# A change to a kernel

A Trainium2 kernel in Tile for eight cores. Each change is traced through the code before it is run; then its result is given, and at the end why.

## The inputs

From the reference program:

~~~python
D_MODEL = 1024
BATCH = 1
SEQ = 512
DEPTH = 1
PLE_DIM = 256
EPS = 1e-6
N_HEADS_MLA = 8
QK_NOPE_DIM = 64
QK_ROPE_DIM = 32
QK_HEAD_DIM = QK_NOPE_DIM + QK_ROPE_DIM
V_HEAD_DIM = 64
Q_LORA_RANK = 768
KV_LORA_RANK = 256
MLA_WIDTH = N_HEADS_MLA * V_HEAD_DIM
ROPE_BASE = 10000.0
Q_BLOCK = 128
HYENA_WIDTH = 512
FILTER_EMB_DIM = 33
FILTER_ORDER = 64
DECAY_TARGET = 1e-2
FAST_DECAY_PCT = 0.3
SLOW_DECAY_PCT = 1.5
MIX_WIDTH = MLA_WIDTH + HYENA_WIDTH
IN_PROJ_WIDTH = Q_LORA_RANK + KV_LORA_RANK + QK_ROPE_DIM + 3 * HYENA_WIDTH
D_FF = 2816
kernel_name = "hybrid_mla_hyena_convffn_ple_block"
_first_inputs = setup_float32
_narrow_inputs = setup_float32
~~~

The reference program's inputs, by name, type and shape, before any split over the cores:

~~~text
x: bfloat16 [1, 512, 1024]
p: bfloat16 [1, 1, 512, 256]
norm_mix: bfloat16 [1, 1024]
w_in: bfloat16 [1, 1024, 2592]
short_conv_w: bfloat16 [1, 3, 1536]
short_conv_b: bfloat16 [1, 1536]
q_norm: bfloat16 [1, 768]
w_uq: bfloat16 [1, 768, 768]
kv_norm: bfloat16 [1, 256]
w_ukv: bfloat16 [1, 256, 1024]
qk_norm_q: bfloat16 [1, 96]
qk_norm_k: bfloat16 [1, 96]
filt_w1: bfloat16 [1, 33, 64]
filt_b1: bfloat16 [1, 64]
filt_w2: bfloat16 [1, 64, 64]
filt_b2: bfloat16 [1, 64]
filt_w3: bfloat16 [1, 64, 64]
filt_b3: bfloat16 [1, 64]
filt_w_out: bfloat16 [1, 64, 1024]
filt_freq: bfloat16 [1, 64]
hyena_bias: bfloat16 [1, 512]
out_norm_attn: bfloat16 [1, 512]
out_norm_hyena: bfloat16 [1, 512]
w_out: bfloat16 [1, 1024, 1024]
norm_ffn: bfloat16 [1, 1024]
w_up: bfloat16 [1, 1024, 5632]
ffn_conv_w: bfloat16 [1, 3, 5632]
ffn_conv_b: bfloat16 [1, 5632]
w_down: bfloat16 [1, 2816, 1024]
w_ple: bfloat16 [1, 256, 1024]
w_ple_gate: bfloat16 [1, 1024, 1024]
ple_norm: bfloat16 [1, 1024]
~~~

## The kernel

This version passes the check below. Parts that the changes do not touch are left out, as marked.

~~~python
import math
from contextlib import ExitStack
import numpy as np
import ml_dtypes
import concourse.bass as bass
from concourse import mybir
from concourse.replica_groups import get_cc_xor_peer_info
BF = mybir.dt.bfloat16
F32 = mybir.dt.float32
HF = mybir.dt.float16
AF = mybir.ActivationFunctionType
OP = mybir.AluOpType
AX = mybir.AxisListType
MT = [(0, 128), (128, 128), (256, 96)]
GROUPS = [list(range(8))]
EPS = 1e-6
CORES = ("core_a", "core_b", "hbm")
def input_shard_spec():
    return {
        "p": (None, None, CORES, None),
        "w_uq": (None, None, CORES),
        "w_ukv": (None, None, CORES),
        "w_down": (None, CORES, None),
        "hyena_bias": (None, CORES),
    }
def _consts():
    f32 = np.float32
    pos = np.arange(512, dtype=f32)
    inv_freq = (10000.0 ** (-np.arange(0, 32, 2, dtype=np.float64) / 32)).astype(f32)
    ang = pos[:, None] * inv_freq[None, :]
    cos, sin = np.cos(ang).astype(f32), np.sin(ang).astype(f32)
    rope = np.concatenate([cos, cos, -sin, sin], axis=1)
# ... lines 33 to 39 left out
    dfk = dfk.reshape(4, 128, 2, 512).transpose(1, 0, 2, 3)
    t = np.linspace(0.0, 1.0, 512, dtype=f32)[:, None]
    fb = np.linspace(1e-4, 15, 16, dtype=f32)
    w = (f32(2.0 * math.pi) * pos / f32(512)).astype(f32)
    a2 = (w[:, None] * fb[None, :]).astype(f32)
    z = np.concatenate([t, np.cos(a2), -np.sin(a2)], axis=-1).astype(f32)
    z2 = np.zeros((128, 256), f32)
# ... lines 47 to 49 left out
    deltas = np.abs(np.linspace(hi, lo, 512, dtype=f32))
    dec = np.exp(-t * deltas[None, :]).astype(f32) * f32(2.0 / 1024)
    dec2 = dec.copy()
    dec2[0] = 0.0
# ... lines 54 to 56 left out
def kernel(tc, ins, outs):
    nc = tc.nc
    V, S, G, T, Q = nc.vector, nc.scalar, nc.gpsimd, nc.tensor, nc.sync
# ... lines 60 to 69 left out
    with ExitStack() as es:
        sb = es.enter_context(tc.sbuf_pool(name="sb", bufs=1))
        pp = es.enter_context(tc.psum_pool(name="pp", bufs=1))
        ET = mybir.EngineType
        es.enter_context(tc.manual_schedule(engines={ET.PE, ET.Activation, ET.SP, ET.DVE, ET.Pool}))
        nps = [0]
        def ps(shape, dt=F32, tag="mm", bufs=5):
            nps[0] += 1
            return pp.tile(shape, dt, name=f"ps{nps[0]}", tag=tag, bufs=bufs)
        def pss(shape, dt=F32):
            return ps(shape, dt, tag="px", bufs=2)
        def st(shape, dt, name, tag=None, bufs=1):
            return sb.tile(shape, dt, name=name, tag=tag or name, bufs=bufs)
        def after(a, b, sync=True):
            tc.add_manual_dep(a.ins, b.ins.name, mybir.DependencyInfo(
                mybir.DependencyClass.Sync if sync else mybir.DependencyClass.NoSync, mybir.DependencyReason.DATA), reason="order")
        wm = st([128, 512], BF, "wm")
        V.memset(wm[:], 0.0)
        warm_ps = ps([128, 512], tag="warm", bufs=1)
        def warm(n, cols=512):
            for _ in range(n):
                T.matmul(warm_ps[:, 0:cols], wm[:, 0:128], wm[:, 0:cols], start=True, stop=True)
# ... lines 92 to 96 left out
        S.dma_start(out=ident[:], in_=id_d[:])
        rmix = st([8, 128], BF, "rmix")
        S.dma_start(out=rmix[:], in_=ins["norm_mix"][0].rearrange("(a b) -> a b", b=128))
# ... lines 100 to 105 left out
        fbr = st([4, 128], BF, "fbr")
        for j, nm in enumerate(["filt_b1", "filt_b2", "filt_b3", "filt_freq"]):
            G.dma_start(out=fbr[j:j + 1].rearrange("a (h b) -> a h b", h=2), in_=ins[nm][:, :].unsqueeze(1).broadcast_to([1, 2, 64]))
        G.dma_start(out=gcr[0:6], in_=ins["q_norm"][0].rearrange("(a b) -> a b", b=128))
        G.dma_start(out=gcr[6:8], in_=ins["kv_norm"][0].rearrange("(a b) -> a b", b=128))
# ... lines 111 to 117 left out
        cc = ccx.__enter__()
        G.dma_start(out=grow[:, 0:96], in_=ins["qk_norm_q"][:, :])
        G.dma_start(out=grow[:, 96:192], in_=ins["qk_norm_k"][:, :])
        pexp = st([128, 8], F32, "pexp")
        V.memset(pexp[:, 0:4], -0.5)
        V.memset(pexp[:, 4:8], 0.5)
        epst = st([128, 1], F32, "epst")
        V.memset(epst[:], EPS)
# ... lines 126 to 138 left out
        W = ins["w_in"][0].rearrange("(t p) d -> p t d", p=128)
# ... lines 140 to 174 left out
        U_ = ins["w_up"][0].rearrange("(t p) d -> p t d", p=128)
        def load(out, in_, dep=None):
            d = Q.dma_start(out=out, in_=in_)
            if dep is not None:
                after(d, dep)
        def loads_mid(dep):
            for j in range(3):
                load(wh[:, :, 64 * j:64 * j + 64], W[:, :, ds(pid * 64 + (1056 + 512 * j), 64)], dep if j == 0 else None)
            load(dfk[:, 0], dfk_d[:, 0])
            fo = ins["filt_w_out"][0].rearrange("p (j c) -> p j c", j=2)[:, :, ds(pid * 64, 64)]
# ... lines 185 to 210 left out
            wup_load(0, 0, 2)
        def wup_load(g, a, b, dep=None):
            load(wup[:, g, a:b], U_[:, a:b, ds(pid * 352 + 2816 * g, 352)], dep)
        def loads_late(dep):
            wup_load(0, 2, 4, dep)
            wup_load(1, 0, 4)
            wup_load(0, 4, 8)
        def loads_dn(dep):
            load(wdn[:, 0:2], ins["w_down"][0][0:256].rearrange("(t p) n -> p t n", p=128), dep)
            load(wdn[0:96, 2], ins["w_down"][0][256:352])
        nr = [0]
        def rsqrt(out, x, shape):
# ... lines 223 to 226 left out
            yi = st(shape, I32, f"rsy{k}")
            tf = st(shape, F32, f"rst{k}")
            y = yi[:].bitcast(F32)
            ops = [lambda: V.tensor_scalar(ti[:], x.bitcast(I32), 1, None, op0=OP.logical_shift_right),
                   lambda: V.tensor_scalar(yi[:], ti[:], -1.0, float(0x5F3759DF), op0=OP.mult, op1=OP.add)]
            for it in range(2):
                o = out if it == 1 else y
                ops += [lambda: V.scalar_tensor_tensor(tf[:], y, -0.5, y, op0=OP.mult, op1=OP.mult),
                        lambda: V.tensor_tensor(tf[:], tf[:], x, op=OP.mult),
                        lambda o=o: V.scalar_tensor_tensor(o, tf[:], 1.5, y, op0=OP.add, op1=OP.mult)]
            return ops
        def weave(*lists):
            for k in range(max(len(l) for l in lists)):
                for l in lists:
                    if k < len(l):
                        l[k]()
        def conv3(out, dg, src):
            T.matmul(out(0, 512), dg(1), src(0, 512), start=True, stop=False)
            T.matmul(out(1, 512), dg(0), src(0, 511), start=False, stop=False)
            T.matmul(out(0, 511), dg(2), src(1, 512), start=False, stop=True)
        MAGIC = 12582912.0
        INV2PI = 1.0 / (2.0 * math.pi)
        hcur = [zT]
        fsc = st([128, 4], F32, "fsc")
        h3 = st([128, 256], BF, "h3")
        ftt = [st([128, 256], F32, f"ftt{j}", tag="ftt", bufs=2) for j in range(3)]
        ftm = [st([128, 256], F32, f"ftm{j}", tag="ftm", bufs=1) for j in range(3)]
        fh = [st([128, 256], F32, f"fh{j}") for j in range(2)]
        def filt_a(j):
            pf = ps([128, 256])
            T.matmul(pf[:], fwbd[:, j], hcur[0][:], start=True, stop=True)
            S.activation(ftt[j][:], pf[:], AF.Identity, scale=fsc[:, 3:4], bias=fsc[:, j:j + 1])
        def filt_b(j, E=V):
            first = E.tensor_scalar(ftm[j][:], ftt[j][:], MAGIC, MAGIC, op0=OP.add, op1=OP.subtract)
            E.tensor_tensor(ftt[j][:], ftt[j][:], ftm[j][:], op=OP.subtract)
            return first
        def filt_c(j):
            o = fh[j] if j < 2 else h3
            S.activation(o[:], ftt[j][:], AF.Sin, scale=2.0 * math.pi * (1 - 2e-7))
            hcur[0] = o
        ssx = st([128, 4], F32, "ssx")
        junk = st([128, 1024], BF, "junk", tag="f2k", bufs=8)
        junk2 = st([128, 1024], BF, "junk2", tag="f2k", bufs=8)
        def sq_x(i):
            S.activation(junk[:], x_sb[:, i], AF.Square, accum_out=ssx[:, i:i + 1])
        def sq_xv(i):
            V.scalar_tensor_tensor(junk2[:], x_sb[:, i], 1.0, x_sb[:, i], op0=OP.mult, op1=OP.mult, accum_out=ssx[:, i:i + 1])
        gmix = st([128, 8], F32, "gmix")
        gcf = st([128, 1], F32, "gcf")
        xT = st([128, 8, 512], HF, "xT")
        c_sb = st([128, 2, 256], HF, "c_sb")
        csq = st([128, 2, 256], BF, "csq")
        stt = st([128, 4], F32, "stt")
        ident_f = st([128, 128], F32, "ident_f")
        identh = st([128, 128], HF, "identh")
        gqk = st([128, 192], F32, "gqk")
        fb = st([128, 4], F32, "fb")
        cpar = st([128, 2, 4], F32, "cpar")
        fpar = st([128, 6, 4], F32, "fpar")
        sx = st([128, 4], F32, "sx")
        rx = st([128, 4], F32, "rx")
        sxe = st([128, 4], F32, "sxe")
        rx2 = st([128, 4], F32, "rx2")
        dgx = st([128, 4, 128], HF, "dgx")
        pcs = {}
        pxt_ = {}
        def x_tr(i):
            pxt_[i] = ps([128, 5, 128], BF), ps([128, 3, 128], BF)
            for c in range(8):
                T.transpose(pxt_[i][c // 5][:, c % 5], x_sb[:, i, 128 * c:128 * c + 128], ident[:])
        def x_ev(i):
            V.tensor_tensor(xT[:, 0:5, 128 * i:128 * i + 128], pxt_[i][0][:], gmix[:, 0:5].unsqueeze(2).broadcast_to([128, 5, 128]), op=OP.mult)
            for c in range(5, 8):
                S.activation(xT[:, c, 128 * i:128 * i + 128], pxt_[i][1][:, c - 5], AF.Copy, scale=gmix[:, c:c + 1])
        def x_mm(i):
            h = i // 2
            if i % 2 == 0:
                pcs[h] = ps([128, 2, 128])
            for c in range(8):
                T.matmul(pcs[h][:, i % 2], w0[:, c], xT[:, c, 128 * i:128 * i + 128], start=(c == 0), stop=(c == 7))
        def x_out(h):
            V.tensor_scalar(c_sb[:, h], pcs[h][:].rearrange("p a b -> p (a b)"), gcf[:], None, op0=OP.mult)
        def x_sq(h):
            S.activation(csq[:, h], pcs[h][:].rearrange("p a b -> p (a b)"), AF.Square)
        sqk = st([128, 4, 64], F32, "sqk")
        sqq = st([128, 4, 96], F32, "sqq")
        skp = st([128, 4], F32, "skp")
        ms = st([128, 2, 4], F32, "ms")
        mkv = st([128, 4], F32, "mkv")
        al = st([128, 4], F32, "al")
        mq = st([128, 4], F32, "mq")
        tm0 = st([128, 4], F32, "tm0")
        wmx = st([128, 4], F32, "wmx")
        rxm = st([128, 4], F32, "rxm")
        s3 = st([128, 2, 4], F32, "s3")
        nk = st([128, 4], F32, "nk")
        akn = st([128, 4], F32, "akn")
        akp = st([128, 4], F32, "akp")
        nq = st([128, 4], F32, "nq")
        rqs = st([128, 4], F32, "rqs")
        qk = st([128, 2, 4, 96], HF, "qk")
        vt = st([128, 4, 64], HF, "vt")
        bc = lambda a, n: a.unsqueeze(2).broadcast_to([128, 4, n])
        dgf = st([128, 3, 128], BF, "dgf")
        def dgf_make():
            cn = MT[2][1]
            for k in range(3):
                G.tensor_scalar(dgf[0:cn, k], ident[0:cn], fpar[0:cn, 5, k:k + 1], None, op0=OP.mult)
        warm(7)
        V.tensor_copy(identh[:], ident[:])
        V.tensor_copy(ident_f[:], ident[:])
        sq_x(0)
        x_tr(0)
        pr = pss([128, 8], BF)
        T.transpose(pr[:], rmix[:], ident[0:8, 0:8])
        V.tensor_copy(gmix[:], pr[:])
        x_ev(0)
        x_tr(1)
        x_ev(1)
        x_tr(2)
        x_ev(2)
        sm1 = pss([128, 8])
        T.matmul(sm1[:, 0:4], fbr[:], ident[0:4, 0:4], start=True, stop=True)
        S.activation(fb[:], sm1[:, 0:4], AF.Copy)
        sm1b = pss([128, 8])
        T.matmul(sm1b[:, 0:1], gcr[:], oh[:], start=True, stop=True)
        V.tensor_copy(gcf[:], sm1b[:, 0:1])
        x_mm(0)
        x_mm(1)
        x_out(0)
        x_tr(3)
        x_ev(3)
        for j in range(3):
            for h in range(2):
                G.tensor_copy(fwbd[64 * h:64 * h + 64, j, 64 * h:64 * h + 64], fst[0:64, j])
        s0, s1, s2 = cc.sems
        ag = lambda d, c_, s_: cc.remote_dma_broadcast_einops(d, c_, remote_sem=s_, repeat="R p f -> S p R f")
        i0 = ag(c_all[0][:], c_sb[:, 0], s0)
        V.tensor_scalar(fsc[:, 3:4], fb[:, 3:4], INV2PI, None, op0=OP.mult)
        V.tensor_scalar(fsc[:, 0:3], fb[:, 0:3], fsc[:, 3:4], None, op0=OP.mult)
        x_mm(2)
        x_mm(3)
        sq_x(1)
        x_sq(0)
        x_out(1)
        sq_xv(3)
        i1 = ag(c_all[1][:], c_sb[:, 1], s1)
        rC = st([128, 2, 4, 32], F32, "rC")
        rS = st([128, 2, 4, 32], F32, "rS")
        gkk = st([128, 64], F32, "gkk")
        dgh = st([128, 2, 3, 128], BF, "dgh")
        rope = cf[:].rearrange("p (i f) -> p i f", i=4)
        def rope_tab(a, E):
            gpe = gqk[:, 96 * a + 64:96 * a + 96]
            bq = lambda g, n: g.unsqueeze(1).broadcast_to([128, 4, n])
            E.tensor_tensor(rC[:, a], rope[:, :, 0:32], bq(gpe, 32), op=OP.mult)
            E.tensor_tensor(rS[:, a, :, 0:16], rope[:, :, 32:48], bq(gpe[:, 16:32], 16), op=OP.mult)
            E.tensor_tensor(rS[:, a, :, 16:32], rope[:, :, 48:64], bq(gpe[:, 0:16], 16), op=OP.mult)
        sm2b = ps([128, 512])
        filt_a(0)
        T.matmul(sm2b[:, 16:208], ones_b[0:1, :], grow[:], start=True, stop=True)
        S.activation(gqk[:], sm2b[:, 16:208], AF.Copy)
        x_sq(1)
        sq_x(2)
        fb0 = filt_b(0)
        rope_tab(1, G)
        rope_tab(0, G)
        pkp = pss([128, 4, 32])
        for i in range(4):
            for c in range(8):
                T.matmul(pkp[:, i], xT[:, c, 128 * i:128 * i + 128], wkp[:, c], start=(c == 0), stop=(c == 7))
        sm2 = pss([128, 512])
        for i in range(4):
            T.matmul(sm2[:, i:i + 1], csq[:, i // 2, 128 * (i % 2):128 * (i % 2) + 128], ones_b[:, 0:1], start=True, stop=True)
        kp = st([128, 4, 32], F32, "kp")
        skq = st([128, 4, 32], F32, "skq")
        V.tensor_copy(stt[:], sm2[:, 0:4])
        i2 = ag(st_all[:], stt[:], s2)
        loads_mid(fb0)
        V.tensor_copy(kp[:], pkp[:])
        filt_c(0)
        S.activation(skq[:], pkp[:], AF.Square)
        V.tensor_scalar(sx[:], ssx[:], 1.0 / 1024, EPS, op0=OP.mult, op1=OP.add)
        G.tensor_tensor(rx[:], sx[:], pexp[:, 0:4], op=OP.pow)
        V.reciprocal(rx2[:], sx[:])
        krp = st([128, 4, 32], F32, "krp")
        kra = st([128, 4, 32], F32, "kra")
        krb = st([128, 4, 32], F32, "krb")
        V.tensor_scalar(sxe[:], sx[:], EPS, None, op0=OP.mult)
        cc.wait_inc(s0, i0, acquire=[c_all[0][:]])
        cc.wait_inc(s1, i1, acquire=[c_all[1][:]])
        cc.wait_inc(s2, i2, acquire=[st_all[:]])
        ccx.__exit__(None, None, None)
        warm(4)
        pkv = ps([128, 4, 128])
        pq = ps([128, 4, 96])
        for i in range(4):
            o = 128 * (i % 2)
            for r in range(2):
                T.matmul(pkv[:, i], c_all[i // 2][:, 6 + r, o:o + 128], wukv[:, r], start=(r == 0), stop=(r == 1))
        S.activation(sqk[:], pkv[:, :, 0:64], AF.Square)
        filt_a(1)
        for i in range(4):
            o = 128 * (i % 2)
            for r in range(6):
                T.matmul(pq[:, i], c_all[i // 2][:, r, o:o + 128], wuq[:, r], start=(r == 0), stop=(r == 5))
        sm2c = pss([128, 12])
        for h in range(2):
            T.matmul(sm2c[64 * h:64 * h + 64, 8:12], crow[:, 128:192], ident[0:4, 0:4], start=True, stop=True)
        cpv = st([128, 1], F32, "cpv")
        for j in range(2):
            T.matmul(sm2c[:, 4 * j:4 * j + 4], crow[:, 64 * j:64 * j + 128], ident[0:4, 0:4], start=True, stop=True)
        V.tensor_tensor(ms[:, 1], st_all[:, 6], st_all[:, 7], op=OP.add)
        V.tensor_tensor(kra[:], kp[:], rC[:, 1], op=OP.mult)
        V.scalar_tensor_tensor(mkv[:], ms[:, 1], 1.0 / 256, sxe[:], op0=OP.mult, op1=OP.add)
        V.tensor_tensor(krb[:, :, 0:16], kp[:, :, 16:32], rS[:, 1, :, 0:16], op=OP.mult)
        V.tensor_tensor(wmx[:], mkv[:], rx2[:], op=OP.mult)
        G.tensor_tensor(rxm[:], wmx[:], pexp[:, 4:8], op=OP.pow)
        V.tensor_tensor(krb[:, :, 16:32], kp[:, :, 0:16], rS[:, 1, :, 16:32], op=OP.mult)
        V.tensor_reduce(skp[:], skq[:], axis=AX.X, op=OP.add)
        V.tensor_reduce(s3[:, 1], sqk[:], axis=AX.X, op=OP.add)
        V.tensor_tensor(skp[:], skp[:], rx2[:], op=OP.mult)
        V.tensor_reduce(ms[:, 0], st_all[:, 0:6].rearrange("p r i -> p i r"), axis=AX.X, op=OP.add)
        V.tensor_scalar(skp[:], skp[:], 1.0 / 96, EPS, op0=OP.mult, op1=OP.add)
        V.tensor_tensor(tm0[:], skp[:], mkv[:], op=OP.mult)
        V.scalar_tensor_tensor(mq[:], ms[:, 0], 1.0 / 768, sxe[:], op0=OP.mult, op1=OP.add)
        V.scalar_tensor_tensor(nk[:], s3[:, 1], 1.0 / 96, tm0[:], op0=OP.mult, op1=OP.add)
        V.tensor_tensor(krp[:], kra[:], krb[:], op=OP.add)
        G.tensor_tensor(akn[:], nk[:], pexp[:, 0:4], op=OP.pow)
        V.tensor_scalar(mq[:], mq[:], 96.0 * EPS, None, op0=OP.mult)
        filt_b(1)
        V.tensor_copy(cpar[:].rearrange("p a b -> p (a b)"), sm2c[:, 0:8])
        V.tensor_copy(cpv[:], sm2c[:, 11:12])
        for k in range(3):
            G.tensor_scalar(dgh[:, 0, k], ident[:], cpar[:, 0, k:k + 1], None, op0=OP.mult)
        for k in range(3):
            G.tensor_scalar(dgh[64:128, 1, k, 64:128], ident[64:128, 64:128], cpar[64:128, 1, k:k + 1], None, op0=OP.mult)
        V.tensor_tensor(gkk[:], gqk[:, 0:64], gqk[:, 96:160], op=OP.mult)
        for i in range(2):
            S.activation(dgx[:, i], ident_f[:], AF.Copy, scale=rx[:, i:i + 1])
        filt_c(1)
        for i in range(2, 4):
            S.activation(dgx[:, i], ident_f[:], AF.Copy, scale=rx[:, i:i + 1])
        ph1 = pss([128, 512])
        def ph1_mm(a, b):
            for c in range(a, b):
                T.matmul(ph1[:], wh[:, c, 0:128], xT[:, c], start=(c == 0), stop=(c == 7))
        ph1_mm(0, 4)
        filt_a(2)
        raq = st([128, 4, 32], F32, "raq")
        rbq = st([128, 4, 32], F32, "rbq")
        qpe = pq[:, :, 64:96]
        V.tensor_tensor(raq[:], qpe, rC[:, 0], op=OP.mult)
        V.tensor_tensor(rbq[:, :, 0:16], qpe[:, :, 16:32], rS[:, 0, :, 0:16], op=OP.mult)
        V.tensor_tensor(rbq[:, :, 16:32], qpe[:, :, 0:16], rS[:, 0, :, 16:32], op=OP.mult)
        V.tensor_tensor(qk[:, 0, :, 0:64], pq[:, :, 0:64], gkk[:].unsqueeze(1).broadcast_to([128, 4, 64]), op=OP.mult)
        V.tensor_tensor(qk[:, 0, :, 64:96], raq[:], rbq[:], op=OP.add)
        qkT = st([96, 2, 512], HF, "qkT")
        def qk_tr(a):
            pt_ = ps([96, 512], HF)
            for i in range(4):
                T.transpose(pt_[:, 128 * i:128 * i + 128], qk[:, a, i], identh[:])
            return pt_
        ptq = qk_tr(0)
        S.activation(sqq[:], pq[:], AF.Square)
        S.activation(qkT[:, 0], ptq[:], AF.Copy)
        V.tensor_tensor(akp[:], akn[:], rxm[:], op=OP.mult)
        V.tensor_tensor(qk[:, 1, :, 0:64], pkv[:, :, 0:64], bc(akn[:], 64), op=OP.mult)
        V.tensor_tensor(qk[:, 1, :, 64:96], krp[:], bc(akp[:], 32), op=OP.mult)
        V.tensor_reduce(s3[:, 0], sqq[:], axis=AX.X, op=OP.add)
        V.tensor_tensor(nq[:], s3[:, 0], mq[:], op=OP.add)
        G.tensor_tensor(rqs[:], nq[:], pexp[:, 0:4], op=OP.pow)
        ptk = qk_tr(1)
        u1 = st([128, 512], BF, "u1", tag="b1k", bufs=6)
        u2 = st([128, 512], BF, "u2", tag="b1k", bufs=6)
        ph1_mm(4, 8)
        pbc = ps([128, 512])
        T.matmul(pbc[:], ones_h[:], dgx[:].rearrange("p a b -> p (a b)"), start=True, stop=True)
        rbc = st([128, 512], F32, "rbc", tag="f2k", bufs=8)
        S.activation(rbc[:], pbc[:], AF.Copy)
        V.tensor_copy(qkT[:, 1], ptk[:])
        filt_b(2)
        filt_c(2)
        S.preload_act_table_set("natural_log_exp_and_others")
        S.activation(al[:], mkv[:], AF.Ln)
        S.activation(al[:], al[:], AF.Exp, scale=-0.5)
        for i in range(4):
            S.activation(vt[:, i], pkv[:, i, 64:128], AF.Copy, scale=al[:, i:i + 1])
        mx = st([128, 4], F32, "mx")
        nm = st([128, 4], F32, "nm")
        sm = st([128, 4], F32, "sm")
        rs = st([128, 4], F32, "rs")
        pe_ = st([128, 4, 512], HF, "pe_")
        PT = st([128, 4, 512], HF, "PT")
        ymix = st([128, 512], BF, "ymix")
        pS = []
        def s_mm(i):
            p_ = pss([128, 512]) if i == 3 else ps([128, 512])
            T.matmul(p_[:], qkT[:, 0, 128 * i:128 * i + 128], qkT[:, 1], start=True, stop=True)
            pS.append(p_)
        def s_max(i):
            V.reduce_max(mx[:, i:i + 1], pS[i][:], axis=AX.X)
        def s_nm(i):
            V.tensor_scalar(nm[:, i:i + 1], mx[:, i:i + 1], rqs[:, i:i + 1], -1.0, op0=OP.mult, op1=OP.mult)
        def s_exp(i):
            S.activation(pe_[:, i], pS[i][:], AF.Exp, scale=rqs[:, i:i + 1], bias=nm[:, i:i + 1], accum_out=sm[:, i:i + 1])
        def s_dg(i):
            V.tensor_scalar(dgs[:, i], identh[:], rs[:, i:i + 1], None, op0=OP.mult)
        def p_tr(i):
            pt = ps([128, 4, 128])
            for j in range(4):
                T.matmul(pt[:, j], pe_[:, i, 128 * j:128 * j + 128], dgs[:, i], start=True, stop=True)
            return pt
        def p_ev(i, pt):
            if i % 2 == 0:
                V.tensor_copy(PT[:, :, 128 * i:128 * i + 128], pt[:])
            else:
                S.activation(PT[:, :, 128 * i:128 * i + 128], pt[:], AF.Copy)
        def p_pv(h):
            for j in range(4):
                for e in range(2):
                    i = 2 * h + e
                    T.matmul(pat[h][64 - 64 * e:128 - 64 * e], vt[:, j], PT[:, j, 128 * i:128 * i + 128], start=(j == 0), stop=(j == 3))
        def p_out(h):
            for e in range(2):
                i = 2 * h + e
                S.activation(ymix[64:128, 128 * i:128 * i + 128], pat[h][64 - 64 * e:128 - 64 * e], AF.Copy)
        dgs = st([128, 4, 128], HF, "dgs")
        s_mm(0)
        s_mm(1)
        s_max(0)
        V.tensor_tensor(u1[:], ph1[:], rbc[:], op=OP.mult)
        ph2 = ps([128, 256])
        for c in range(8):
            for h in range(2):
                T.matmul(ph2[64 * h:64 * h + 64], wh[:, c, 128:192], xT[:, c, 256 * h:256 * h + 256], start=(c == 0), stop=(c == 7))
        for h in range(2):
            c_ = slice(256 * h, 256 * h + 256)
            V.tensor_tensor(u2[64:128, c_], ph2[64 * h:64 * h + 64], rbc[64 * h:64 * h + 64, c_], op=OP.mult)
        pv1 = ps([128, 512])
        conv3(lambda a, b: pv1[:, a:b], lambda k: dgh[:, 0, k], lambda a, b: u1[:, a:b])
        phf = pss([128, 4, 2, 64])
        for i in range(4):
            T.matmul(phf[:, i].rearrange("p a b -> p (a b)"), h3[:, 128 * (i % 2):128 * (i % 2) + 128], fwo[:, i // 2], start=True, stop=(i > 0))
            if i == 0:
                T.matmul(phf[:, i, 0], e0[:], hb[:], start=False, stop=True)
        pv2 = ps([128, 256])
        for k in (1, 0, 2):
            for h in range(2):
                a, b = max(256 * h, 1 - k), min(256 * h + 256, 513 - k)
                T.matmul(pv2[64 - 64 * h:128 - 64 * h, a - 256 * h:b - 256 * h], dgh[64:128, 1, k, 64:128], u2[64:128, a + k - 1:b + k - 1],
                         start=(k == 1), stop=(k == 2))
        vh = st([128, 512], F32, "vh", tag="f2k", bufs=8)
        for h in range(2):
            q_ = slice(64 - 64 * h, 128 - 64 * h)
            S.activation(vh[64:128, 256 * h:256 * h + 256], pv2[q_], AF.Identity, bias=cpv[q_])
        s_max(1)
        hd = st([128, 4, 2, 64], F32, "hd", tag="f2k", bufs=8)
        V.tensor_tensor(hd[:], phf[:], dec[:], op=OP.mult)
        hsd = st([128, 2, 4, 64], BF, "hsd")
        G.tensor_tensor(hsd[:, 0], hd[:, :, 0], hd[:, :, 1], op=OP.add)
        G.tensor_tensor(hsd[:, 1], hd[:, :, 0], hd[:, :, 1], op=OP.subtract)
        s_nm(0)
        s_exp(0)
        x0 = st([128, 256], F32, "x0")
        for h in range(2):
            S.activation(x0[64 * h:64 * h + 64], pv1[0:64, 256 * h:256 * h + 256], AF.Identity, bias=cpar[0:64, 0, 3:4])
        s_mm(2)
        s_mm(3)
        pk = pss([128, 2, 4, 64])
        for cs in range(2):
            for kt in range(4):
                for i in range(4):
                    T.matmul(pk[:, cs, kt], dfk[:, i, cs, 128 * kt:128 * kt + 128], hsd[:, cs, i],
                             start=(i == 0), stop=(i == 3))
        uu = st([128, 512], BF, "uu", tag="b1k", bufs=6)
        V.scalar_tensor_tensor(uu[64:128], pv1[64:128], cpar[64:128, 0, 3:4], vh[64:128], op0=OP.add, op1=OP.mult)
        s_nm(1)
        s_exp(1)
        put = ps([128, 4, 64], BF)
        for i in range(4):
            T.transpose(put[:, i], uu[64:128, 128 * i:128 * i + 128], ident[64:128, 64:128])
        s_max(2)
        uT = st([128, 4, 64], BF, "uT")
        V.tensor_copy(uT[:], put[:])
        kk = st([128, 2, 4, 64], F32, "kk")
        S.activation(kk[:], pk[:], AF.Copy)
        s_nm(2)
        s_exp(2)
        s_max(3)
        V.reciprocal(rs[:, 0:2], sm[:, 0:2])
        s_nm(3)
        s_exp(3)
        pu = [ps([128, 4, 64]) for _ in range(2)]
        for cs in range(2):
            for kt in range(4):
                for i in range(4):
                    T.matmul(pu[cs][:, kt], dft[:, i, cs, 128 * kt:128 * kt + 128], uT[:, i],
                             start=(i == 0), stop=(i == 3))
        p1 = st([128, 2, 4, 64], BF, "p1", tag="b1k", bufs=6)
        p2 = st([128, 2, 4, 64], BF, "p2", tag="b1k", bufs=6)
        yf = st([128, 2, 4, 64], BF, "yf", tag="b1k", bufs=6)
        for i in range(2):
            s_dg(i)
        pt0 = p_tr(0)
        pt1 = p_tr(1)
        V.tensor_tensor(p1[:, 0], pu[0][:], kk[:, 0], op=OP.mult)
        S.activation(PT[:, :, 0:128], pt0[:], AF.Copy)
        V.tensor_tensor(p2[:, 0], pu[0][:], kk[:, 1], op=OP.mult)
        V.reciprocal(rs[:, 2:3], sm[:, 2:3])
        V.tensor_tensor(p1[:, 1], pu[1][:], kk[:, 1], op=OP.mult)
        s_dg(2)
        V.tensor_tensor(p2[:, 1], pu[1][:], kk[:, 0], op=OP.mult)
        V.reciprocal(rs[:, 3:4], sm[:, 3:4])
        V.tensor_tensor(yf[:, 0], p1[:, 0], p1[:, 1], op=OP.subtract)
        s_dg(3)
        V.tensor_tensor(yf[:, 1], p2[:, 0], p2[:, 1], op=OP.add)
        pt2 = p_tr(2)
        S.activation(PT[:, :, 128:256], pt1[:], AF.Copy)
        pat = [pss([128, 128]) for _ in range(2)]
        p_pv(0)
        pt3 = p_tr(3)
        py = [ps([128, 256]) for _ in range(2)]
        for cs in range(2):
            for kt in range(4):
                for h in range(2):
                    T.matmul(py[h][64 * h:64 * h + 64], yf[:, cs, kt], dft[:, kt, cs, 256 * h:256 * h + 256],
                             start=(cs == 0 and kt == 0), stop=(cs == 1 and kt == 3))
        p_out(0)
        p_ev(2, pt2)
        p_ev(3, pt3)
        p_pv(1)
        p_out(1)
        sm3 = ps([128, 6, 4])
        for gu in range(2):
            for m, (c0, cn) in enumerate(MT):
                T.matmul(sm3[0:cn, gu * 3 + m], frow[:, gu, c0:c0 + cn], ident[0:4, 0:4], start=True, stop=True)
        ppt = pss([128, 2, 64], BF)
        for j in range(2):
            T.transpose(ppt[:, j], pblk[:, 128 * j:128 * j + 128], ident[0:64, 0:64])
        pT = st([128, 2, 64], BF, "pT")
        fold = st([128, 128], F32, "fold")
        eh = st([128, 512], HF, "eh")
        for h in range(2):
            V.tensor_tensor(ymix[0:64, 256 * h:256 * h + 256], py[h][64 * h:64 * h + 64], x0[64 * h:64 * h + 64], op=OP.mult)
        V.tensor_copy(pT[:], ppt[:])
        par = st([128, 16], F32, "par")
        pr2 = pss([128, 16], BF)
        T.transpose(pr2[:], rows[:], ident[0:16, 0:16])
        V.tensor_copy(par[:], pr2[:])
        for m, (c0, cn) in enumerate(MT):
            V.tensor_copy(fpar[0:cn, m:6:3], sm3[0:cn, m:6:3])
        V.tensor_tensor(fold[:, 0:64], ident_f[:, 0:64], ident_f[:, 64:128], op=OP.add)
        V.tensor_copy(fold[:, 64:128], fold[:, 0:64])
        yb = st([128, 8, 64], BF, "yb")
        fin = st([128, 8, 512], BF, "fin", tag="C8")
        re = st([128, 1], F32, "re")
        gp = st([128, 512], F32, "gp", tag="f2k", bufs=8)
        esq = st([128, 512], F32, "esq", tag="f2k", bufs=8)
        es1 = st([128, 1], F32, "es1")
        with tc.collective(replica_groups=GROUPS, shared_outs=[yb[:]], sems=1) as cc:
            (s0,) = cc.sems
            i0 = cc.remote_dma_broadcast_einops(yb[:], ymix[:], remote_sem=s0, rearrange="R p (S t) -> S p R t")
            loads_late(cc.last_trigger)
            dgf_make()
            G.memset(fin[:], 0.0)
            px = [pss([128, 4, 64]) for _ in range(2)]
            for c in range(8):
                T.matmul(px[c // 4][:, c % 4], xblk[:, 128 * c:128 * c + 128], ident[0:64, 0:64], start=(c % 4 == 0), stop=False, skip_group_check=True)
            pe2 = ps([128, 512])
            for hf in range(2):
                for j in range(2):
                    T.matmul(pe2[64 * hf:64 * hf + 64], pT[:, j], wple[:, j, 512 * hf:512 * hf + 512], start=(j == 0), stop=(j == 1))
            pgp = ps([128, 512])
            for hf in range(2):
                T.matmul(pgp[64 * hf:64 * hf + 64], ones_b[0:1, 0:64], prow[:, 512 * hf:512 * hf + 512], start=True, stop=True)
            cc.wait_inc(s0, i0, acquire=[yb[:]])
        ysq = st([128, 8, 64], BF, "ysq", tag="b1k", bufs=6)
        S.activation(ysq[:, 0:3], yb[:, 0:3], AF.Square)
        V.tensor_tensor(ysq[:, 3:8], yb[:, 3:8], yb[:, 3:8], op=OP.mult)
        yg = st([128, 8, 64], F32, "yg", tag="f2k", bufs=8)
        V.tensor_tensor(yg[:], yb[:], par[:, 0:8].unsqueeze(2).broadcast_to([128, 8, 64]), op=OP.mult)
        pn = ps([128, 64])
        for r in range(8):
            T.matmul(pn[:], bd[:], ysq[:, r], start=(r == 0), stop=(r == 7))
        rn = st([128, 64], F32, "rn")
        S.activation(rn[:], pn[:], AF.Ln, bias=epst[:])
        S.activation(rn[:], rn[:], AF.Exp, scale=-0.5)
        S.activation(esq[:], pe2[:], AF.Square, accum_out=es1[:])
        S.activation(gp[:], pgp[:], AF.Copy)
        warm(4)
        yn = st([128, 8, 64], BF, "yn")
        for hf in range(2):
            V.tensor_tensor(yn[:, 4 * hf:4 * hf + 4], yg[:, 4 * hf:4 * hf + 4], rn[:].unsqueeze(1).broadcast_to([128, 4, 64]), op=OP.mult)
        h2 = st([128, 8, 64], BF, "h2")
        xsq = st([128, 8, 64], BF, "xsq", tag="b1k", bufs=6)
        x1 = st([128, 8, 64], F32, "x1", tag="f2k", bufs=8)
        rn2 = st([128, 64], F32, "rn2")
        HP = [(0, 2), (2, 4), (4, 8)]
        h_all = [st([128, 8, b - a, 64], BF, f"h_all{a}") for a, b in HP]
        r_all = st([128, 8, 64], F32, "r_all")
        wgt = st([128, 8, 1024], BF, "wgt", tag="W16")
        wgd = ins["w_ple_gate"][0].rearrange("(t p) n -> p t n", p=128)
        pes = ps([128, 1])
        for h in range(2):
            if h:
                T.matmul(pes[:], fold[:], es1[:], start=True, stop=True)
                S.activation(re[:], pes[:], AF.Ln, scale=1.0 / 1024, bias=epst[:])
                S.activation(re[:], re[:], AF.Exp, scale=-0.5)
                V.tensor_scalar(re[:], re[:], 0.5, None, op0=OP.mult)
            for hf in range(2):
                for c in range(4):
                    for r in range(4 * hf, 4 * hf + 4):
                        T.matmul(px[h][:, c], wout[:, r, 512 * h + 128 * c:512 * h + 128 * c + 128], yn[:, r], start=False,
                                 stop=(r == 7), skip_group_check=True)
            for a, b in ((0, 2), (2, 4)) if h == 0 else ((0, 4),):
                h2i = V.tensor_tensor(h2[:, 4 * h + a:4 * h + b], px[h][:, a:b],
                                par[:, 8 + 4 * h + a:8 + 4 * h + b].unsqueeze(2).broadcast_to([128, b - a, 64]), op=OP.mult)
            S.activation(xsq[:, 4 * h:4 * h + 4], px[h][:], AF.Square)
        act = st([128, 3, 512], BF, "act")
# ... lines 747 to 751 left out
        def up_mm(j, *parts):
# ... lines 753 to 761 left out
            if 2 in parts:
# ... lines 763 to 766 left out
                if q < 5:
                    y = st([128, 512], F32, f"uy{j}", tag="f2k", bufs=8)
                    S.activation(y[0:cn], u[0:cn], AF.Identity, scale=fpar[0:cn, q, 1:2], bias=fpar[0:cn, q, 3:4])
                    cvs[j] = y
        def up_tap(j, k):
            m, gu = order[j]
            cn, q = MT[m][1], gu * 3 + m
            u, y = ups[j], cvs[j]
            a, b, sh = (1, 512, slice(0, 511)) if k == 0 else (0, 511, slice(1, 512))
            V.scalar_tensor_tensor(y[0:cn, a:b], u[0:cn, sh], fpar[0:cn, q, k:k + 1], y[0:cn, a:b], op0=OP.mult, op1=OP.add)
        def up_tap_pool(j, k):
            m, gu = order[j]
            cn, q = MT[m][1], gu * 3 + m
            u, y = ups[j], cvs[j]
            a, b, sh = (1, 512, slice(0, 511)) if k == 0 else (0, 511, slice(1, 512))
            t = st([128, 512], F32, f"ut{k}", tag="f2k", bufs=8)
            S.activation(t[0:cn], u[0:cn], AF.Identity, scale=fpar[0:cn, q, k:k + 1])
            G.tensor_tensor(y[0:cn, a:b], t[0:cn, sh], y[0:cn, a:b], op=OP.add)
        def up_silu(j):
            cn = MT[order[j][0]][1]
            sg = st([128, 512], BF, f"sg{j}", tag="b1k", bufs=6)
            S.activation(sg[0:cn], cvs[j][0:cn], AF.Silu)
            cvs[j] = sg
        def up_conv(j):
            m, gu = order[j]
            cn, q = MT[m][1], gu * 3 + m
            p_ = ps([128, 512])
            u = ups[j]
            conv3(lambda a, b: p_[0:cn, a:b], lambda k: dgf[0:cn, k, 0:cn], lambda a, b: u[0:cn, a:b])
            cvs[j] = p_
        def up_prod(j):
            m, gu = order[j]
            cn, q = MT[m][1], gu * 3 + m
            V.scalar_tensor_tensor(act[0:cn, m], cvs[j][0:cn], fpar[0:cn, q, 3:4], cvs[j - 1][0:cn], op0=OP.add, op1=OP.mult)
        with tc.collective(replica_groups=GROUPS, shared_outs=[h[:] for h in h_all] + [r_all[:]], sems=4) as cc:
# ... lines 802 to 810 left out
            for c in range(8):
                T.matmul(pn2[:], mean_b[:], xsq[:, c], start=(c == 0), stop=(c == 7))
            S.activation(rn2[:], pn2[:], AF.Ln, bias=epst[:])
            S.activation(rn2[:], rn2[:], AF.Exp, scale=-0.5)
            up_mm(0, 0)
            up_mm(1, 0)
            i1 = cc.remote_dma_broadcast_einops(r_all[:], rn2[:], remote_sem=cc.sems[3], repeat="R p f -> S p R f")
            loads_dn(cc.last_trigger)
            for k in range(4):
                load(wgt[:, 2 * k:2 * k + 2], wgd[:, 2 * k:2 * k + 2], None)
            S.preload_act_table_set("silu_and_others")
            V.scalar_tensor_tensor(eh[:], pe2[:], re[:], gp[:], op0=OP.mult, op1=OP.mult)
# ... lines 823 to 850 left out
        def down(c, ms):
            if c == 7:
                pd7.extend([ps([128, 256]), ps([128, 256])])
            elif 0 in ms:
                pds[c] = pss([128, 512]) if c in (4, 5) else ps([128, 512])
            for m in ms:
                cn = MT[m][1]
                if c < 7:
                    T.matmul(pds[c][:], wdn[0:cn, m, 128 * c:128 * c + 128], act[0:cn, m], start=(m == 0), stop=(m == 2))
                else:
                    for h in range(2):
                        T.matmul(pd7[h][:], wdn[0:cn, m, 128 * c:128 * c + 128], act[0:cn, m, 256 * h:256 * h + 256], start=(m == 0), stop=(m == 2))
        with tc.collective(replica_groups=GROUPS, shared_outs=[d[:] for d in dn], sems=4) as cc:
            def down_out(c):
                dst = part[:, c // 2, :, c % 2]
                pd = pds[c][:].rearrange("p (s t) -> p s t", s=8) if c < 7 else None
                if c == 7:
                    S.activation(dst[:, 0:4], pd7[0][:].rearrange("p (s t) -> p s t", s=4), AF.Copy)
                    V.tensor_copy(dst[:, 4:8], pd7[1][:].rearrange("p (s t) -> p s t", s=4))
                elif c % 2 == 0:
                    V.tensor_copy(dst, pd)
                else:
                    S.activation(dst, pd, AF.Copy)
                if c % 2:
# ... lines 875 to 897 left out
        def dn_sum(k):
            pd = pss([128, 2, 64])
            for r in range(8):
                T.matmul(pd[:], ident[:], dn[k][:, r], start=(r == 0), stop=(r == 7))
            V.tensor_tensor(x2[:, 2 * k:2 * k + 2], pd[:], x1[:, 2 * k:2 * k + 2], op=OP.add)
        def gate(k, q):
            for c in (2 * k, 2 * k + 1):
                for hf in range(2):
                    o = 512 * hf + 256 * q
                    T.matmul(pgt[q][64 * hf:64 * hf + 64], x2[:, c], wgt[:, c, o:o + 256], start=(c == 0), stop=(c == 7))
        def x2_tr(k):
            for c in (2 * k, 2 * k + 1):
                hf = c // 4
                T.matmul(pxt[k % 2][64 * hf:64 * hf + 64, 128 * (c % 2):128 * (c % 2) + 128], x2[:, c], ident[:], start=True, stop=True)
# ... lines 912 to 931 left out
        with tc.collective(replica_groups=GROUPS, shared_outs=[fin[:]], sems=3) as cc:
            for q in range(2):
                S.activation(th[:, sl[q]], pgt[q][:], AF.Tanh, scale=0.5)
            for q in range(2):
                if q:
# ... lines 937 to 939 left out
            for arm in tc.SwitchCoreId([mybir.EngineType.Pool]):
# ... lines 941 to 943 left out
                for q in range(2):
                    cc.remote_dma(fin[:, r, sl[q]], ob[:, sl[q]], remote_sem=cc.sems[2 if q else r // 4], pid=to.peer_pid,
                                  routing_id=to.peer_routing_id, dma_engine_mask=to.peer_dma_mask)
                if r == 0:
# ... lines 948 to 955 left out
~~~

## The check

Each version is built for the chip and then run in the instruction-level simulator with its race detector on. The run must end, and the outputs must be finite and agree with the reference within bounds. A version can fail by a data race, a semaphore race, a deadlock, NaN or inf, wrong values, a read of memory that it has not written, or a refusal by the build. The simulator fills memory that was never written with NaN and refuses most reads of bytes that still belong to an earlier tile. Tile gives a tile its slot at its first write; tiles of one tag take their slots in the order in which the code first writes them, while other ready work may be reordered; a deadlock over slots is found when the kernel is built.

## Change 1, to the kernel above

~~~diff
--- before.py
+++ after.py
@@ -324,6 +324,7 @@
         akp = st([128, 4], F32, "akp")
         nq = st([128, 4], F32, "nq")
         rqs = st([128, 4], F32, "rqs")
+        nrq = st([128, 4], F32, "nrq")
         qk = st([128, 2, 4, 96], HF, "qk")
         vt = st([128, 4, 64], HF, "vt")
         bc = lambda a, n: a.unsqueeze(2).broadcast_to([128, 4, n])
@@ -496,6 +497,8 @@
         V.tensor_reduce(s3[:, 0], sqq[:], axis=AX.X, op=OP.add)
         V.tensor_tensor(nq[:], s3[:, 0], mq[:], op=OP.add)
         G.tensor_tensor(rqs[:], nq[:], pexp[:, 0:4], op=OP.pow)
+        G.tensor_scalar(nrq[:], rqs[:], -1.0, None, op0=OP.mult)
+        G.tensor_tensor(al[:], mkv[:], pexp[:, 0:4], op=OP.pow)
         ptk = qk_tr(1)
         u1 = st([128, 512], BF, "u1", tag="b1k", bufs=6)
         u2 = st([128, 512], BF, "u2", tag="b1k", bufs=6)
@@ -508,8 +511,6 @@
         filt_b(2)
         filt_c(2)
         S.preload_act_table_set("natural_log_exp_and_others")
-        S.activation(al[:], mkv[:], AF.Ln)
-        S.activation(al[:], al[:], AF.Exp, scale=-0.5)
         for i in range(4):
             S.activation(vt[:, i], pkv[:, i, 64:128], AF.Copy, scale=al[:, i:i + 1])
         mx = st([128, 4], F32, "mx")
@@ -527,11 +528,11 @@
         def s_max(i):
             V.reduce_max(mx[:, i:i + 1], pS[i][:], axis=AX.X)
         def s_nm(i):
-            V.tensor_scalar(nm[:, i:i + 1], mx[:, i:i + 1], rqs[:, i:i + 1], -1.0, op0=OP.mult, op1=OP.mult)
+            G.tensor_tensor(nm[:, i:i + 1], mx[:, i:i + 1], nrq[:, i:i + 1], op=OP.mult)
         def s_exp(i):
             S.activation(pe_[:, i], pS[i][:], AF.Exp, scale=rqs[:, i:i + 1], bias=nm[:, i:i + 1], accum_out=sm[:, i:i + 1])
         def s_dg(i):
-            V.tensor_scalar(dgs[:, i], identh[:], rs[:, i:i + 1], None, op0=OP.mult)
+            (V if i == 3 else G).tensor_scalar(dgs[:, i], identh[:], sm[:, i:i + 1], None, op0=OP.divide)
         def p_tr(i):
             pt = ps([128, 4, 128])
             for j in range(4):
@@ -580,17 +581,16 @@
         for h in range(2):
             q_ = slice(64 - 64 * h, 128 - 64 * h)
             S.activation(vh[64:128, 256 * h:256 * h + 256], pv2[q_], AF.Identity, bias=cpv[q_])
+        s_nm(0)
+        s_exp(0)
         s_max(1)
+        s_nm(1)
         hd = st([128, 4, 2, 64], F32, "hd", tag="f2k", bufs=8)
         V.tensor_tensor(hd[:], phf[:], dec[:], op=OP.mult)
         hsd = st([128, 2, 4, 64], BF, "hsd")
         G.tensor_tensor(hsd[:, 0], hd[:, :, 0], hd[:, :, 1], op=OP.add)
         G.tensor_tensor(hsd[:, 1], hd[:, :, 0], hd[:, :, 1], op=OP.subtract)
-        s_nm(0)
-        s_exp(0)
-        x0 = st([128, 256], F32, "x0")
-        for h in range(2):
-            S.activation(x0[64 * h:64 * h + 64], pv1[0:64, 256 * h:256 * h + 256], AF.Identity, bias=cpar[0:64, 0, 3:4])
+        s_exp(1)
         s_mm(2)
         s_mm(3)
         pk = pss([128, 2, 4, 64])
@@ -599,23 +599,23 @@
                 for i in range(4):
                     T.matmul(pk[:, cs, kt], dfk[:, i, cs, 128 * kt:128 * kt + 128], hsd[:, cs, i],
                              start=(i == 0), stop=(i == 3))
+        s_max(2)
+        s_nm(2)
         uu = st([128, 512], BF, "uu", tag="b1k", bufs=6)
         V.scalar_tensor_tensor(uu[64:128], pv1[64:128], cpar[64:128, 0, 3:4], vh[64:128], op0=OP.add, op1=OP.mult)
-        s_nm(1)
-        s_exp(1)
         put = ps([128, 4, 64], BF)
         for i in range(4):
             T.transpose(put[:, i], uu[64:128, 128 * i:128 * i + 128], ident[64:128, 64:128])
-        s_max(2)
+        s_dg(0)
+        s_max(3)
+        s_nm(3)
         uT = st([128, 4, 64], BF, "uT")
         V.tensor_copy(uT[:], put[:])
+        s_dg(1)
         kk = st([128, 2, 4, 64], F32, "kk")
         S.activation(kk[:], pk[:], AF.Copy)
-        s_nm(2)
         s_exp(2)
-        s_max(3)
-        V.reciprocal(rs[:, 0:2], sm[:, 0:2])
-        s_nm(3)
+        s_dg(2)
         s_exp(3)
         pu = [ps([128, 4, 64]) for _ in range(2)]
         for cs in range(2):
@@ -626,23 +626,21 @@
         p1 = st([128, 2, 4, 64], BF, "p1", tag="b1k", bufs=6)
         p2 = st([128, 2, 4, 64], BF, "p2", tag="b1k", bufs=6)
         yf = st([128, 2, 4, 64], BF, "yf", tag="b1k", bufs=6)
-        for i in range(2):
-            s_dg(i)
         pt0 = p_tr(0)
         pt1 = p_tr(1)
         V.tensor_tensor(p1[:, 0], pu[0][:], kk[:, 0], op=OP.mult)
         S.activation(PT[:, :, 0:128], pt0[:], AF.Copy)
         V.tensor_tensor(p2[:, 0], pu[0][:], kk[:, 1], op=OP.mult)
-        V.reciprocal(rs[:, 2:3], sm[:, 2:3])
         V.tensor_tensor(p1[:, 1], pu[1][:], kk[:, 1], op=OP.mult)
-        s_dg(2)
         V.tensor_tensor(p2[:, 1], pu[1][:], kk[:, 0], op=OP.mult)
-        V.reciprocal(rs[:, 3:4], sm[:, 3:4])
         V.tensor_tensor(yf[:, 0], p1[:, 0], p1[:, 1], op=OP.subtract)
         s_dg(3)
         V.tensor_tensor(yf[:, 1], p2[:, 0], p2[:, 1], op=OP.add)
         pt2 = p_tr(2)
         S.activation(PT[:, :, 128:256], pt1[:], AF.Copy)
+        x0 = st([128, 256], F32, "x0")
+        for h in range(2):
+            S.activation(x0[64 * h:64 * h + 64], pv1[0:64, 256 * h:256 * h + 256], AF.Identity, bias=cpar[0:64, 0, 3:4])
         pat = [pss([128, 128]) for _ in range(2)]
         p_pv(0)
         pt3 = p_tr(3)
~~~

### Trace

**Step 1. Hunks in order.**
- New `nrq`, [128,4] F32 in SBUF, own tag.
- Pool writes `nrq = -rqs` and `al = mkv ** -0.5`.
- The ScalarE Ln and Exp that made `al` go.
- `s_nm` moves from V to G and reads `mx`, `nrq`. `s_dg` becomes a divide by `sm`, on G for i = 0..2 and on V for 3.
- `s_nm(0)`, `s_exp(0)`, `s_nm(1)`, `s_exp(1)` move up; the `x0` block leaves this place.
- `s_max(2)`, `s_nm(2)`, `s_max(3)`, `s_nm(3)`, `s_dg(0..2)` are spread out; the `rs` reciprocals go.
- `x0` now follows the evacuation of `pt1`, so `pv1` (tag "mm", 5 slots) lives longer.

**Step 2. Does `al` keep its value and its writer?** `G.tensor_tensor(al[:], mkv[:], pexp[:, 0:4], op=OP.pow)` uses `V.memset(pexp[:, 0:4], -0.5)`, so `al = mkv^-0.5`, equal to exp(-0.5 ln mkv). `mkv` comes from V's `V.scalar_tensor_tensor(mkv[:], ms[:, 1], ...)`, earlier in the code. The only printed consumer is the `vt` loop, later. All operands are SBUF, so the PSUM ban on GpSimd is not touched. The table preload before `vt` remains, and the next table function is Exp, which that set holds.

**Step 3. Is `nm` the same quantity?** Before: mx·rqs·(-1). Now: mx·(-rqs). `nrq` is written across all four columns before the first `s_nm`. Each `s_nm(i)` takes `mx[:, i:i+1]`, written by `s_max(i)`. In the new order `s_max(0)` precedes `s_nm(0)`, and likewise for 1, 2 and 3. The maxima are read from PSUM by V; G sees only SBUF. Values and first writes hold.

The Trainium skill warns in its GPSIMD page that consecutive Pool instructions do not synchronise the Q7 cores when one reads partitions another core wrote. Here `nrq` reads `rqs` in the same partitions, hence each core reads its own. V producers and ScalarE consumers are cross-engine edges that Tile tracks.

**Step 4. Is the divide right and legal?** `dgs[:, i] = identh / sm[:, i:i+1]`. The diagonal is 1/sm and the rest is 0/sm = 0. Each row's largest exponent is exp(0), so sm is near 1 or more, at most about 512; the reciprocal fits fp16. Operand order is tensor op scalar, not reversed. `identh` and `dgs` are HF in SBUF, the scalar is [128,1] F32. The Trainium skill does not list divide among ALU ops for GpSimd tensor-scalar instructions; the kernel already uses pow there. No printed rule is broken, but this remains a residual legality risk.

Every read of `sm[:, i]` follows `s_exp(i)` in code: 0 and 1 are exponentiated before `s_dg(0)`, `s_exp(2)` stands directly before `s_dg(2)`, and `s_exp(3)` before `s_dg(3)` on V. `rs` now has no writer and no printed reader, so no unwritten bytes are consumed.

**Step 5. Can the in-order queues form a cycle?** New orders:
- G: nm0, nm1, hsd0, hsd1, nm2, dg0, nm3, dg1, dg2.
- ACT: vh halves, exp0, exp1, kk, exp2, exp3, PT from pt0, PT from pt1, x0, p_out(0).
- V: max0, u1, u2, max1, hd, max2, uu, max3, uT, p1/p2, yf0, dg3, yf1.

hsd needs `hd`, whose V predecessors need only ph1, ph2, rbc and pS1. nm2 needs max2, which needs `s_mm(2)`; PE issues that before the `pk` matmuls that wait for hsd. `kk` waits for pk, thus for hsd, which G issues before dg0. dg0 waits for exp0, already ahead of kk on ACT. nm3 waits for max3; V before it has uu, which needs vh, at the front of ACT. exp3 needs nm3; dg2 needs exp2; neither waits for the other's successor. The chain is acyclic.

**Step 6. Does the longer life of `pv1` block the five "mm" slots?** First-write order: pS0, pS1, ph2, pv1, pv2, pS2, put, pu0, pu1, pt0, pt1, pt2, pt3, py0, py1.

Under strict rotation pu1 would need pv1's slot, five tiles later, while x0 stands behind PT from pt0. That would be a cycle, so the rotation question must be settled. Earlier first writes run pkv, pf(1), pq, pf(2), ptq, ptk. Rotation would give ptk the slot of pkv, which is read by `vt` after `S.activation(rbc[:], pbc[:], AF.Copy)`, and pbc follows ptk on PE. That too would be a cycle, in code that passes; so a slot is any free one, as Tile's free pool describes.

Counting free slots:
- pS2: ph2 is free after the u2 halves.
- put, pu0, pu1: live are pv1, pS2, put, pu0, pu1, five in all; pS0, pS1 and pv2 are freed by exp0, exp1 and vh, none of which waits for pu1.
- pt0 and pt1 need put and pS2 back: uT and exp2 return them, with neither waiting for PE beyond put and pk. Live: pv1, pu0, pu1, pt0, pt1.
- pt2 needs one: pu0 is returned by `p2[:, 0]`, or pt0 by ACT's PT copy. Both precede x0 and need only pu, kk and pt0.
- pt3, py0, py1: pu0, pu1, pt0, pt1 and then pv1 return, with x0 waiting only for pt1's copy.

The peak is exactly five, and every wait points backwards.

**Step 7. Tag "px", two slots.** Order: sm2c, ph1, phf, pS3, pk, pat0, pat1. pk takes phf's slot once `hd` has read it; hd stands before max2 on V and waits for nothing from pk. pat0 and pat1 need kk and exp3, both ahead of x0 on ACT.

**Step 8. `x0` late.** Rows 0..63 and 64..127 are both written before `V.tensor_tensor(ymix[0:64, ...], py..., x0...)`. `pv1` still belongs to its tile, because its release waits for every reader. The first writes of `vh` and `hd` keep their tag order in f2k.

**Step 9. Weighing.** No ordering, value or slot fault was found. The riskiest new access is x0's late read of `pv1`, closed by pt2 obtaining a slot from pu0 or pt0, both released ahead of x0. The remaining doubt is the divide on G and V. The forecast is a pass.

Verdict before the run: it passes the check (chance of passing: 82 in 100).

### Result

The version was refused by the build.

~~~text
AssertionError: tensor_scalar on nc.gpsimd: op0=divide and op1=bypass must each be one of bypass, add, subtract, mult, max, min, is_equal, is_gt, is_ge, is_le, is_lt, the Pool engine's TENSOR_SCALAR op set (neuron-cc: NCC_IXCG966 "Instruction engine check failed (Pool)"; a bit-vector op pair is a Vector-engine-only form there, NCC_IBIR766). not_equal and the bit-vector ops run on nc.vector.tensor_scalar; divide, pow, mod and abs_max on neither engine's tensor_scalar
~~~

## Trying a fix

The message refuses a `tensor_scalar` on `nc.gpsimd` with `op0=divide` and an unused `op1`. The change's `s_dg` line issues exactly that for i = 0, 1 and 2. The message also says that divide runs on neither engine's `tensor_scalar`, so the V form for i = 3 would be refused too. Step 4 of the trace left the divide open as a doubt and drew support from `pow`, but the kernel uses `pow` only in `G.tensor_tensor`. A repair has to supply 1/sm before a multiply, which both engines accept. Pool can make it by the existing `tensor_tensor` form with exponent -1, from a ninth column of `pexp`. That keeps the reciprocals off V, as the change intended, where restoring `V.reciprocal` would not. No other printed `tensor_scalar` uses divide or pow.

~~~diff
--- before.py
+++ after.py
@@ -119,5 +119,6 @@
         G.dma_start(out=grow[:, 0:96], in_=ins["qk_norm_q"][:, :])
         G.dma_start(out=grow[:, 96:192], in_=ins["qk_norm_k"][:, :])
-        pexp = st([128, 8], F32, "pexp")
+        pexp = st([128, 9], F32, "pexp")
+        V.memset(pexp[:, 8:9], -1.0)
         V.memset(pexp[:, 0:4], -0.5)
         V.memset(pexp[:, 4:8], 0.5)
@@ -533,5 +534,6 @@
             S.activation(pe_[:, i], pS[i][:], AF.Exp, scale=rqs[:, i:i + 1], bias=nm[:, i:i + 1], accum_out=sm[:, i:i + 1])
         def s_dg(i):
-            (V if i == 3 else G).tensor_scalar(dgs[:, i], identh[:], sm[:, i:i + 1], None, op0=OP.divide)
+            G.tensor_tensor(rs[:, i:i + 1], sm[:, i:i + 1], pexp[:, 8:9], op=OP.pow)
+            (V if i == 3 else G).tensor_scalar(dgs[:, i], identh[:], rs[:, i:i + 1], None, op0=OP.mult)
         def p_tr(i):
             pt = ps([128, 4, 128])
~~~

Multiply is in the message's list, and `pow` by a per-partition tile already builds on Pool. Each `rs` column is written just before its use, after its `s_exp`. The new Pool-to-V edge for i = 3 waits only for `s_exp(3)`, whose `nm` column Pool made earlier, so no cycle arises. `pexp` grows by four bytes per partition. The remaining risk is a slot or queue fault around the late `x0` that the refusal hid; the counts of step 6 hold, so a pass is likely. Chance of passing: 87 in 100.

The patched version passed the check.

The run confirms that the build accepts both instructions of the new `s_dg` and that values, slots and queues pass the check; the patched version was not run on a chip. The patch cures the fault for the check. The divide on V was replaced too, but no run tested that part alone. It gives up the single-instruction divide: each `s_dg` now needs a Pool `pow` before its multiply, and the one for i = 3 ties V to Pool.

## Why change 1 failed

The deciding rule comes from the message: an ALU op must be in the set of that instruction on that engine, and divide is in neither engine's `tensor_scalar` set. `s_dg(0)` comes first in code order and is likely the call that raised; the V form was not reached. Before the change these lines were protected by `V.reciprocal` into `rs` and a `V.tensor_scalar` with `op0=OP.mult`.

On a chip. The build refuses this version, so no program exists and nothing reaches a chip.

The trace in hindsight. Step 4 went wrong. It reached the exact line and asked whether divide is legal, then closed with "the kernel already uses pow there". That is false: the printed pow calls are `G.tensor_tensor(..., op=OP.pow)`, a different instruction.

Reading the printed `tensor_scalar` calls of the kernel before the change would have shown that on G only `op0=OP.mult` occurs, and that its plain reciprocals are taken with `V.reciprocal`. The divide had no support in the code, and should have weighed more than a "residual legality risk". Step 9 then reduced it to "the remaining doubt" and forecast a pass.

Step 5 also says that the V predecessors of `hd` need "only ph1, ph2, rbc and pS1", leaving out `pS[0]`, which `s_max(0)` reads. The omission makes no cycle, because `s_mm(0)` is issued earlier on PE. The conclusions of Steps 5 and 6, no cycle and enough slots with the late `x0`, agree with the run of the patched version, which keeps that order.

To carry over. When a change puts a new ALU op into `tensor_scalar`, or moves the call to Pool, check that op against that instruction's own set on that engine; an op seen in `tensor_tensor` is no evidence for it.
